# A change to a kernel

A Trainium2 kernel in Tile. Each change is traced through the code before it is run; then its result is given, and at the end why.

## The inputs

From the reference program:

~~~python
D_MODEL = 1024
BATCH = 1
SEQ = 256
DEPTH = 2
GRID_W = 64
CTX_LEN = 256
HEAD_DIM = 64
A_HEADS = (D_MODEL // HEAD_DIM) // 2
A_KV_HEADS = 2
A_WIDTH = A_HEADS * HEAD_DIM
B_HEADS = (D_MODEL // HEAD_DIM) // 2
B_WIDTH = B_HEADS * HEAD_DIM
DECAY_LORA = 64
ICLR_LORA = 64
GATE_LORA = 128
C_HEADS = D_MODEL // HEAD_DIM
C_KV_HEADS = 4
C_WIDTH = C_HEADS * HEAD_DIM
WINDOW = 128
Q_BLOCK = 128
D_FF = 2816
N_MOD = 9
ROPE_THETA = 10000.0
EPS = 1e-6
GN_EPS = 64e-5
NEG_BIG = -1e30
A_COLS = A_WIDTH + 2 * A_KV_HEADS * HEAD_DIM
A_SPLITS = (A_WIDTH, A_WIDTH + A_KV_HEADS * HEAD_DIM)
RWKV_COLS = 3 * B_WIDTH + 2 * DECAY_LORA + 2 * ICLR_LORA + GATE_LORA
RWKV_SPLITS = (B_WIDTH, 2 * B_WIDTH, 3 * B_WIDTH, 3 * B_WIDTH + 2 * DECAY_LORA,
               3 * B_WIDTH + 2 * DECAY_LORA + 2 * ICLR_LORA)
EVEN_COLS = A_COLS + RWKV_COLS
ODD_COLS = C_WIDTH + 2 * C_KV_HEADS * HEAD_DIM
ODD_SPLITS = (C_WIDTH, C_WIDTH + C_KV_HEADS * HEAD_DIM)
ATTN_QBLOCK = 128
def setup_inputs(seed=0):
    out = dict(first_inputs(seed))
    for name, value in second_inputs(seed + 1).items():
        if name != "x":
            out[name + "_2"] = value
    return out
def setup_inputs(seed=0):
    import zlib
    import numpy as np
    out = dict(_drawn_inputs(seed))
    spreads = {}
    factors = {'q_gain': 8.0,
     'k_gain': 8.0,
     'rwkv_w2': 4.206,
     'rwkv_k_k': 6.811,
     'rwkv_k_a': 4.948,
     'rwkv_gn_w': 8.0,
     'rwkv_gn_b': 8.0,
     'sink': 8.0,
     'l0_norm_2': 5.519,
     'l0_b_mod_2': 3.897,
     'l0_mla_q_norm_2': 8.0,
     'l0_mla_w_uq_2': 4.408,
     'l0_mla_kv_norm_2': 8.0,
     'l0_mlstm_conv_b_2': 64.0,
     'l0_mlstm_b_i_2': 63.922,
     'l0_mlstm_norm_2': 6.803,
     'l1_norm_2': 3.949,
     'l1_b_mod_2': 4.035,
     'l1_gla_norm_2': 8.0,
     'l1_na_rpb_2': 8.0}
    for name, (base, spread) in spreads.items():
        noise = np.random.default_rng([zlib.crc32(name.encode()), seed]).standard_normal(out[name].shape)
        drawn = base * np.exp(spread * noise) if base else spread * noise
        out[name] = __import__('jax').numpy.asarray(drawn.astype(out[name].dtype))
    for name, factor in factors.items():
        out[name] = (out[name] * factor).astype(out[name].dtype)
    return out
~~~

## The kernel

This version passes the check below. Parts that the changes do not touch are left out, as marked.

~~~python
# ... lines 1 to 4 stand in the diff
from concourse import mybir
F32 = mybir.dt.float32
F32R = mybir.dt.float32r
AF = mybir.ActivationFunctionType
ALU = mybir.AluOpType
AX = mybir.AxisListType
PSUM = bass.MemoryType.PSUM
D = 1024
KD = 8
# ... lines 14 to 16 left out
LAT = slice(0, 256)
CTX = slice(256, 512)
BOTH = slice(0, 512)
def weave(*gens):
    gens = [g if isinstance(g, tuple) else (g, 1) for g in gens]
    while gens:
        for g in list(gens):
            for _ in range(g[1]):
                try:
                    next(g[0])
# ... lines 27 to 32 stand in the diff
            return
        yield
class Net:
    def __init__(self, es, tc, ins, out):
        self.es, self.tc, self.nc = es, tc, tc.nc
# ... lines 38 to 43 left out
        self.hp = p("h", 1)
        self.rings, self.n_ring, self.turn = [(p("ring", 1, side="right"), 3, 3)], 0, {}
# ... lines 46 to 50 left out
        self.par = {}
        small, at = self.load(self.const, "small"), 0
# ... lines 53 to 58 left out
        self.X = self.res.tile([128, KD, 512], F32, name="X")
# ... lines 60 to 63 left out
        self.one = self.const.tile([128, 1], F32, name="one")
# ... lines 65 to 74 left out
        for k, src in (("a", "c_a"), ("b", "c_b")):
# ... lines 76 to 81 left out
        t = pool.tile(list(a.shape), F32, tag="c_" + name, name="c_" + name)
        self.nc.sync.dma_start(t, a)
        self.par[name] = t
        return t
    def ring(self, es, raw, split):
        self.n_ring += 1
        self.rings.append((es.enter_context(self.tc.tile_pool(name=f"ring{self.n_ring}", bufs=1, side="right")), raw, split))
# ... lines 89 to 91 left out
        pool, raw, split = self.rings[n % len(self.rings)]
# ... lines 93 to 98 left out
    def wload(self, w, r0, kt, c0, n):
        nc = self.nc
        _, raw = self.wraw(w[r0:r0 + kt * 128, c0:c0 + n].rearrange("(k p) n -> p k n", p=128), kt, n)
        hi, lo = self.wtile("wh", F32R), self.wtile("wl", F32R)
        nc.scalar.copy(hi[:, : kt * n], raw)
        nc.vector.tensor_tensor(lo[:, : kt * n], raw, hi[:, : kt * n].bitcast(F32), ALU.subtract)
        r = lambda t: t[:, : kt * n].rearrange("p (k n) -> p k n", n=n)
        return r(hi), r(lo)
    def mm3(self, ps, a, b, first, last):
        mm = self.nc.tensor.matmul
# ... lines 109 to 115 stand in the diff
            nb = min(step, ncols - b)
            wh, wl = self.wload(w, r0, kt, c0 + b, nb)
            for s in range(0, nb, 128):
                ns = min(128, nb - s)
                q = self.psa.tile([128, 512], F32, tag="a", name="ps_pr")
                for k in range(kt):
# ... lines 122 to 127 stand in the diff
        hi, lo = h
        for s, _ in segs:
            for (wh, wl), q, m, done in tiles:
                for k in range(KD):
# ... lines 132 to 138 stand in the diff
        for k0 in range(0, kt, step):
            wh, wl = self.wload(w, k0 * 128, step, c0, ncols)
            for t in toks:
                if k0 == 0:
                    q[t] = self.psa.tile([128, 512], F32, tag="a", name="ps_pt")
                sl = slice(t * 128, t * 128 + 128)
                for k in range(k0, k0 + step):
# ... lines 146 to 151 stand in the diff
        nch_all = w.shape[1] // 512
        for g in range((nch_all + 3) // 4):
# ... lines 154 to 196 left out
            for j in (2 * g, 2 * g + 1):
                if j in fixes:
                    mul, add = fixes[j]
                    v = M[:, :, j * 8:(j + 1) * 8]
                    nc.vector.tensor_scalar(v, v, float(mul), float(add), ALU.mult, ALU.add)
# ... lines 202 to 210 stand in the diff
        self.psx = p("psx", x) if x else None
    def tick(self, n=1, left=99):
        for _ in range(n):
# ... lines 214 to 223 left out
    def rstd(self, src, ngroups, ones, ntok, eps, dst, psp=None, scale=1.0):
        nc = self.nc
        nt = ntok // 128
        ps = psp("ps_ss") if psp else self.psn.tile([128, 512], F32, tag="n", name="ps_ss")
# ... lines 228 to 230 left out
        nc.scalar.activation(dst, v, AF.Sqrt, bias=eps, scale=scale)
# ... lines 232 to 234 left out
    def stats(self, X, seg, bank=None):
        nc, pool = self.nc, self.normp
        bank = bank or (lambda name: self.psn.tile([128, 512], F32, tag="n", name=name))
# ... lines 238 to 247 left out
        ps = bank("ps_nb")
# ... lines 249 to 252 left out
    def ahead(self, seg, bank=None):
        self.early[seg.start] = self.stats(self.X, seg, bank)
    def split(self, hi, lo, src, eh, el):
        nc = self.nc
        if eh == "a":
            nc.scalar.copy(hi, src)
        elif eh == "v":
            nc.vector.tensor_copy(hi, src)
        else:
            nc.gpsimd.tensor_scalar(hi, src, 1.0, None, ALU.mult)
        (nc.gpsimd if el == "p" else nc.vector).tensor_tensor(lo, src, hi.bitcast(F32), ALU.subtract)
    def modulated(self, mod, segs):
        hi, lo, post = mod
# ... lines 266 to 273 left out
        hi, lo = h[:, 0], h[:, 1]
# ... lines 275 to 279 left out
                t = self.normp.tile([128, 256], F32, tag="nt", name="nt", bufs=4)
# ... lines 281 to 290 left out
        nc, p, X = self.nc, self.normp, self.X
        g = self.par["gains"][:, 0:8]
        hi, lo, post = mod
# ... lines 294 to 304 left out
        ps = self.psn.tile([128, 512], F32, tag="n", name="ps_ss")
# ... lines 306 to 323 left out
        nc.vector.tensor_tensor(gg, g, self.M["s0"][:, 0, 8:16], ALU.mult)
# ... lines 325 to 329 left out
    def residual(self, ps, m, name, j, segs, X=None):
        X = self.X if X is None else X
        for s, i in segs:
            x = X[:, m, s]
            self.nc.vector.scalar_tensor_tensor(x, ps[:, s], self.M[name][:, i, j * 8 + m:j * 8 + m + 1], x, ALU.mult, ALU.add)
    def ffn(self, l, f, name, j, segs, ticks, before=lambda: None, tail=lambda: None):
# ... lines 336 to 406 left out
    def even_mixer(self, segs, ring):
        nc, tc = self.nc, self.tc
        w = self.i["even_w_in"]
        with ExitStack() as es:
            front = p = es.enter_context(tc.tile_pool(name="em", bufs=1))
# ... lines 412 to 429 left out
            kt, vt = (p.tile([128, 4, 512], F32, tag=n, name=n) for n in ("kt", "vt"))
# ... lines 431 to 442 left out
            with e2:
# ... lines 444 to 457 left out
                    def f(m, ps):
                        d = dst[m]
                        sq = pp.tile([128, 512], F32, tag="t", name="qsq", bufs=2)
                        nc.scalar.activation(sq, ps, AF.Square)
                        r = pp.tile([128, 4, 2], F32, tag="qr", name="qr", bufs=2)
                        self.rstd(sq, 2, self.par["head64"], 512, self.eps[:, 0:1], r)
                        raw = pp.tile([128, 512], F32, tag="t2", name="qraw", bufs=2)
                        nc.scalar.activation(raw, ps, AF.Copy, scale=gain)
                        rb = self.psx.tile([128, 512], F32, tag="x", name="ps_qr")
                        self.bcast_heads(pp, rb, r)
                        nc.vector.tensor_tensor(d, raw, rb, ALU.mult)
                        self.rope1(d[:, :256], LAT)
# ... lines 470 to 483 left out
                self.proj(h, w, 768, 512, 512, lambda m, ps: shift(m, ps, rt[:, m]))
                self.proj(h, w, 1792, 512, 512, lambda m, ps: shift(8 + m, ps, vt[:, m]))
                nc.vector.tensor_copy(kb[64:128], ka[0:64])
# ... lines 487 to 499 stand in the diff
        nt = r.shape[1]
        rb = pool.tile([128, nt, 2, 64], F32, tag=tag, name="rb", bufs=1)
        self.nc.vector.tensor_copy(rb, r.unsqueeze(3).to_broadcast([128, nt, 2, 64]))
        for t in range(nt):
            self.nc.tensor.transpose(ps[:, t * 128:(t + 1) * 128], rb[:, t].rearrange("p g e -> p (g e)"), self.ident)
    def attend(self, p, pss, pst, pso, heads, q0s, n, q, k, v, scale, out, pre=None, sink=None, ahead=2, reverse=False, ring=True):
        nc = self.nc
        nk, nq = n // 128, len(q0s) * 128
        units = [(m, par, b) for m in heads for par in range(2) for b in range(len(q0s))]
        E, PT = {}, {}
# ... lines 510 to 557 left out
                values(units[j][0])
            yield
# ... lines 560 to 566 stand in the diff
        for st, n0, nk in ((0, 0, 4), (1, 256, 2)):
            yield from self.attend(
# ... lines 569 to 573 left out
    def rwkv(self, es, er, front, rt, kt, vt, lora, kkr, E, attention, out):
        nc, tc = self.nc, self.tc
        pr, lw, mk = self.par["em_par"], self.par["em_lora"], self.par["em_mask"]
# ... lines 577 to 585 left out
        T = lambda name, shape, bufs=1: p.tile(shape, F32, tag=name, name=name, bufs=bufs)
        ARw = self.hp.tile([128, 2, 4, 16, 2, 32], F32, tag="h", name="ARw")
        spare = [self.wtile(tag, F32) for tag in ("wr", "wh", "wl") for _ in range(3)]
        BKw = [[spare[4 * d + m].rearrange("p (c a t) -> p c a t", a=2, t=32) for m in range(4)] for d in range(2)]
        ZT, ZM = spare[8][:, 256:512], spare[8][:, 512:1024].rearrange("p (x c) -> p x c", x=2)
# ... lines 591 to 595 left out
            half = pf.tile([128, 1], F32, name="half")
# ... lines 597 to 653 left out
        with ExitStack() as e2:
            pf = e2.enter_context(tc.tile_pool(name="rwf", bufs=1))
# ... lines 656 to 664 left out
        half = [slice(64 * x, 64 * x + 64) for x in range(2)]
        Q = lambda b: slice(32 * b, 32 * b + 32)
        VS = [T(f"VS{i}", [128, 2, 2, 4, 64]) for i in range(4)]
# ... lines 668 to 674 stand in the diff
                    nc.tensor.transpose(tr[:, m * 128:m * 128 + 128], vt[:, m, sl], self.ident)
                nc.scalar.copy(vt[:, :, sl], tr.rearrange("p (m f) -> p m f", m=4))
                if i:
                    yield
        def prepare(J, U):
            AR = U["AR"] = T("AR", [128, 2, 2, 2, 4, 64], 2)
            TM = U["TM"] = T("TM", [128, 2, 2, 4, 64], 2)
            Z = U["Z"] = T("Z", [128, 2, 4, 32], 2)
# ... lines 683 to 693 left out
            N = spare[8][:, 0:256].rearrange("p (d m t) -> p d m t", d=2, m=4)
            for k in range(2):
                for par in range(2):
# ... lines 697 to 706 stand in the diff
                    rw = half[1 - par]
                    nc.vector.tensor_tensor(AR[rw, par, k], Gv[k][rw], mgm[rw].unsqueeze(2).to_broadcast([64, 2, 4, 64]), ALU.mult)
                yield
            for d in range(2):
# ... lines 711 to 723 left out
                for par in range(2):
# ... lines 725 to 728 left out
                    e = (e[:, :, ::-1] if d else e).unsqueeze(3).to_broadcast([64, 4, 2, 64])
# ... lines 730 to 736 stand in the diff
                    for b in range(4):
# ... lines 738 to 759 left out
        order = [(d, m, par) for m in range(4) for par in range(2) for d in range(2)]
        def chain(J, U):
            AR, TM, Z = (U[n] for n in ("AR", "TM", "Z"))
            c = C0(J)
            for i in range(2):
# ... lines 765 to 778 left out
                for d, m, par in order:
                    b = qz(par, ks[d])
                    nc.tensor.matmul(up[Q(b), m], Z[Q(b), d, m], rs[Q(b), m], start=True, stop=True, tile_position=(32 * b, 32 * b))
                for d in range(2):
# ... lines 783 to 794 stand in the diff
                        nc.vector.tensor_tensor(Sn[rw, par], se[rw], Sv[rw], ALU.add)
# ... lines 796 to 808 left out
        def readout(sel, banks):
            flat = lambda t: t.rearrange("p m t -> p (m t)")
            like = lambda t, v: t.rearrange("p m (a t) -> p m a t", a=v.shape[2])
            banks = list(banks)
            def Q(name):
                banks.append(banks.pop(0))
                return P(banks[-1], name)
            rv, kv = sel(rt), sel(kt)
            gv = sel(lora[2].unsqueeze(1))[:, 0]
            yc = Q("ps_yc")
            nc.tensor.matmul(yc, self.par["centre"], rv, start=True, stop=True)
            sq, ycs = T("ysq", [128, 4, 128]), T("ycs", [128, 4, 128])
            nc.scalar.activation(flat(sq), yc, AF.Square)
            nc.vector.tensor_copy(flat(ycs), yc)
            yield
            r = T("yr", [128, 4, 2])
            self.rstd(flat(sq), 2, self.par["head64"], 512, self.eps[:, 1:2], r, Q)
            yield
            rb = Q("ps_yr")
            self.bcast_heads(p, rb, r, "ysq")
            nc.vector.tensor_tensor(flat(ycs), flat(ycs), rb, ALU.mult)
            b = Q("ps_g2")
            for m in range(4):
                nc.tensor.matmul(b[:, m * 128:m * 128 + 128], g2[:, m * 128:m * 128 + 128], gv, start=True, stop=True)
            yield
            for m in range(4):
                if m % 2:
                    nc.scalar.activation(ycs[:, m], ycs[:, m], AF.Identity, scale=gn_w[:, m:m + 1], bias=gn_b[:, m:m + 1])
                else:
                    nc.vector.tensor_scalar(ycs[:, m], ycs[:, m], gn_w[:, m:m + 1], gn_b[:, m:m + 1], ALU.mult, ALU.add)
            nc.vector.tensor_tensor(like(ycs, rv), like(ycs, rv), kv, ALU.add)
            nc.vector.tensor_tensor(rv, like(ycs, rv), like(b.rearrange("p (m t) -> p m t", m=4), rv), ALU.mult)
            yield
        span = lambda t0: lambda t: t[:, :, t0:t0 + 128].unsqueeze(2)
        ends = lambda t: t[:, :, 0:256].rearrange("p m (a t) -> p m a t", a=4)[:, :, 0::3]
        U = {}
        weave(turn_v(), prepare(0, U))
        for J in range(7):
# ... lines 847 to 850 left out
            weave(*g)
            U = Un
# ... lines 853 to 860 stand in the diff
        n = toks.stop - toks.start
        sw = self.psx.tile([128, 512], F32, tag="x", name="ps_sw")
        nc.tensor.matmul(sw[:, :n], self.par["swap"], d, start=True, stop=True)
        t = self.normp.tile([128, 256], F32, tag="nt", name="qsw", bufs=4)[:, :n]
# ... lines 865 to 914 left out
    def mla_mlstm(self, segs):
        nc, tc = self.nc, self.tc
        w = self.i["l0_w_in_2"]
        with ExitStack() as es:
            front = p = es.enter_context(tc.tile_pool(name="s0", bufs=1))
# ... lines 920 to 936 left out
            with ExitStack() as e2:
# ... lines 938 to 1006 left out
                mv = p.tile([128, 4, 4, 129], F32, tag="mv", name="mv")
                mo = p.tile([128, 4, 512], F32, tag="mo", name="mo")
# ... lines 1009 to 1018 left out
                self.proj(h, w, 2736, 1024, 512, lambda m, ps: nc.scalar.activation(z[m], ps, AF.Silu))
            with ExitStack() as e2:
# ... lines 1021 to 1030 stand in the diff
                pa, *ps = self.attn_pools(e2, 2, 1, 1)
                yield from attention(pa, ps)
            halves.append(out(es))
            yield from until(halves[0], "late")
        weave(first(), scan)
        weave(halves[0])
# ... lines 1037 to 1049 left out
        ps = self.psx.tile([128, 512], F32, tag="x", name="ps_rp")
        r = slice(64, 96)
        nc.tensor.matmul(ps[r, :256], self.par["perm2"][r], d[r, :256], start=True, stop=True, tile_position=(64, 64))
        t = self.normp.tile([128, 256], F32, tag="nt", name="rp", bufs=4)
# ... lines 1054 to 1060 left out
        ig, b, Gl = gt["ig"], gt["b"], gt["Gl"]
# ... lines 1062 to 1076 left out
        half = (slice(0, 32), slice(32, 64))
# ... lines 1078 to 1096 left out
        pb = self.psx.tile([128, 512], F32, tag="x", name="ps_gb")
# ... lines 1098 to 1112 left out
    def mla(self, pa, ps, q, k, va, z):
        nc = self.nc
        for st, n0, nk in ((1, 256, 2), (0, 0, 4)):
            def out(m, o):
                zs = z[m][:, st * 256:st * 256 + 256]
                nc.vector.tensor_tensor(zs, o, zs, ALU.mult)
            yield from self.attend(pa, *ps, range(4), (st * 256, st * 256 + 128), nk * 128,
                                   lambda h, q0: q[h][:, q0:q0 + 128], lambda h: k[h][:, n0:512],
                                   lambda h, j: va[:, j + (4 - nk), h * 64:h * 64 + 64], 96 ** -0.5, out)
# ... lines 1122 to 1125 left out
        psg = es.enter_context(tc.tile_pool(name="mlg", bufs=1, space=PSUM))
        psh = es.enter_context(tc.tile_pool(name="mlh", bufs=1, space=PSUM))
        self.spare = lambda name: pss.tile([128, 512], F32, tag="s", name=name)
        T = lambda name, shape, bufs=1: p.tile(shape, F32, tag=name, name=name, bufs=bufs)
# ... lines 1130 to 1176 left out
                u, sq = (self.normp.tile([128, 256], F32, tag="nt", name="u", bufs=4)[:, :128] for _ in range(2))
# ... lines 1178 to 1193 left out
    def gla_na(self, segs):
        nc, tc = self.nc, self.tc
        w = self.i["l1_w_in_2"]
        with ExitStack() as es:
            front = p = es.enter_context(tc.tile_pool(name="s1", bufs=1))
# ... lines 1199 to 1207 left out
            gq = [T(f"gq{h}", [128, 256]) for h in range(4)]
            gk = [T(f"gk{h}", [128, 512]) for h in range(4)]
            ls = [T(f"ls{h}", [128, 512]) for h in range(4)]
            gv, nv = T("gv", [128, 4, 512]), p.tile([128, 4, 512], F32, tag="nv", name="nv")
# ... lines 1212 to 1221 stand in the diff
                        for par in range(2):
                            d = dst[2 * m + par]
                            rw = slice(64 * par, 64 * par + 64)
                            nc.scalar.activation(d[0:64], ps[rw, :n], AF.Copy, scale=scale)
# ... lines 1226 to 1233 stand in the diff
                    self.mm3(ps[:64], [wh[:, kk], wl[:, kk]], [h[0][:, kk], h[1][:, kk]], kk == 0, kk == KD - 1)
# ... lines 1235 to 1250 left out
                for hd, a in enumerate(e):
                    nc.gpsimd.tensor_tensor(ls[hd], ls[hd], a, ALU.subtract)
# ... lines 1253 to 1277 stand in the diff
        def pre(s, h, b):
            sv = s[:, 0:256].rearrange("p (r c) -> p r c", r=4)
            nc.vector.tensor_tensor(sv, sv, nb[:, h, 2 - 2 * b:6 - 2 * b], ALU.add)
        def out(m, o):
            nc.vector.tensor_tensor(z[4 + m], o, z[4 + m], ALU.mult)
        yield from self.attend(pa, *ps, range(4), (0, 128), 512, lambda h, q0: nq[h // 2][rows(h), q0:q0 + 128],
                               lambda h: nk[h // 2][rows(h)], lambda h, j: nv[:, j, h * 64:h * 64 + 64], 0.125, out, pre, reverse=True)
    def gla(self, es, front, gq, gk, ls, gv, z, gain):
        nc, tc = self.nc, self.tc
        p = es.enter_context(tc.tile_pool(name="gl", bufs=1))
        psg = es.enter_context(tc.tile_pool(name="glg", bufs=3, space=PSUM))
        pso = es.enter_context(tc.tile_pool(name="glo", bufs=1, space=PSUM))
# ... lines 1290 to 1308 stand in the diff
            B = T("B", [128, 2])
# ... lines 1310 to 1317 left out
            c = T("c", [128, 256])
# ... lines 1319 to 1330 stand in the diff
                (nc.gpsimd if l % 2 else nc.vector).tensor_tensor(
                    v(D[:, l]), v(b), v(bs)[:, :, n - 1:n].to_broadcast([128, 128 // n, 2 * n]), ALU.subtract)
# ... lines 1333 to 1352 left out
            for l in range(7):
                n = 1 << l
# ... lines 1355 to 1368 stand in the diff
            nc.vector.tensor_tensor(qe, gq[h], E[:, 0], ALU.mult)
            nc.vector.tensor_scalar(qe[0:64, 128:256], qe[0:64, 128:256], B16[0:64, 0:1], None, ALU.mult)
# ... lines 1371 to 1407 stand in the diff
                self.bcast(rb[:, t * 128:(t + 1) * 128], r[:, t])
            nc.vector.tensor_tensor(z[h], raw, rb[:, :256], ALU.mult)
            yield
    def out_proj(self, name, src, w, mod, j, segs):
        nc, tc = self.nc, self.tc
        n = sum(s.stop - s.start for s, _ in segs)
        with ExitStack() as e2:
            pp = e2.enter_context(tc.tile_pool(name=name, bufs=1))
# ... lines 1416 to 1418 left out
            for m in range(8):
                self.split(oh[:, m], ol[:, m], src[m], "a" if m % 2 else "v", "p" if m % 3 == 2 else "v")
# ... lines 1421 to 1427 stand in the diff
            for k in ks:
                hi[k], lo[k] = place(k)
                self.split(hi[k], lo[k], src[k], "a" if k % 2 else "v", "v")
        def part(ks, ms, first):
            for m2 in ms[::2]:
                wh, wl = self.wload(w, ks[0] * 128, 4, m2 * 128, 256)
                for m in (m2, m2 + 1):
                    if first:
                        q[m] = self.psa.tile([128, 512], F32, tag="a", name="ps_pr")
                    sl = slice(128 * (m - m2), 128 * (m - m2) + 128)
                    for i, k in enumerate(ks):
                        self.mm3(q[m][:, :n], [wh[:, i, sl], wl[:, i, sl]], [hi[k], lo[k]], first and i == 0, not first and i == 3)
                        if i % 2:
                            yield
                    if not first:
                        self.residual(q[m], m, mod, j, segs)
# ... lines 1444 to 1452 left out
        if end == 6:
# ... lines 1454 to 1457 left out
            for s, i in segs:
                for m in (6, 7):
                    sl = slice(128 * (m - 6), 128 * (m - 6) + 128)
                    for x, k in enumerate(ks):
                        wh, wl = ws[x // 4]
                        self.mm3(q[m][:, s], [wh[:, x % 4, sl], wl[:, x % 4, sl]], [hi[k][:, s], lo[k][:, s]], x == 0, x == 7)
                    self.residual(q[m], m, mod, j, [(s, i)])
# ... lines 1465 to 1470 stand in the diff
        fs = {1: (1, 1)}
        segs = [(LAT, 0), (CTX, 1)]
        m0 = self.mod_steps("0", self.i["w_mod"][0], fx)
        def first():
# ... lines 1475 to 1480 left out
                      self.mod_steps("s0", self.i["l0_w_mod_2"], fs, "l0_norm"), self.mod_steps("s1", self.i["l1_w_mod_2"], fs, "l1_norm")]
        ahead = lambda: self.ahead(LAT)
# ... lines 1483 to 1522 left out
        dst = self.X[:, :, LAT]
# ... lines 1524 to 1533 left out
                t = self.normp.tile([128, 256], F32, tag="nt", name="nt", bufs=4)
# ... lines 1535 to 1540 left out
def layout(I):
    A = {}
    f = lambda a: np.ascontiguousarray(np.asarray(a))
    col = lambda a: np.asarray(a).reshape(-1, 128).T
# ... lines 1545 to 1564 left out
    pos = np.arange(256)
# ... lines 1566 to 1575 left out
    s_, t_ = np.arange(32)[:, None], np.arange(32)[None, :]
# ... lines 1577 to 1581 left out
    mask = np.tile(np.concatenate(tri + lev + [s_ == t_], axis=1).astype(np.float32), (4, 1)).reshape(2, 2, 32, -1)
# ... lines 1583 to 1587 left out
    p_, j_ = np.arange(128)[:, None], np.arange(128)[None, :]
# ... lines 1589 to 1622 left out
    ws = np.zeros((1024, 64), np.float32)
    for d in range(2):
# ... lines 1625 to 1632 stand in the diff
    A["na_mask"] = np.where((kc >= c0) & (kc < c0 + 16), np.float32(0), np.float32(-1e31))
    for k in ("l1_w_in_2", "l1_w_out_2", "l1_na_rpb_2", "l0_w_in_2", "l0_mla_w_uq_2", "l0_mla_w_ukv_2", "l0_w_out_2"):
        A[k] = f(I[k])
    for k in ("w_mod", "ffn_in", "ffn_out", "l0_w_mod_2", "l1_w_mod_2"):
        A[k] = f(I[k])
# ... lines 1638 to 1650 left out
~~~

## The check

Each version is built for the chip and then run in the instruction-level simulator with its race detector on. The run must end, and the outputs must be finite and agree with the reference within bounds. A version can fail by a data race, a semaphore race, a deadlock, NaN or inf, wrong values, a read of memory that it has not written, or a refusal by the build. The simulator fills memory that was never written with NaN and refuses most reads of bytes that still belong to an earlier tile. Tile gives a tile its slot at its first write; tiles of one tag take their slots in the order in which the code first writes them, while other ready work may be reordered; a deadlock over slots is found when the kernel is built.

## Change 1, to the kernel above

~~~diff
--- before.py
+++ after.py
@@ -1,4 +1,5 @@
 from contextlib import ExitStack
+from itertools import zip_longest
 import numpy as np
 import concourse.bass as bass
 import concourse.tile as tile
@@ -27,6 +28,11 @@
                 except StopIteration:
                     gens.remove(g)
                     break
+def weave_first(gen, *gens):
+    for _ in gen:
+        for g, n in gens:
+            for _ in range(n):
+                next(g, None)
 def until(gen, mark):
     for x in gen:
         if x == mark:
@@ -109,7 +115,13 @@
         mm(ps, a[0], b[0], start=first, stop=False)
         mm(ps, a[0], b[1], start=False, stop=False)
         mm(ps, a[1], b[0], start=False, stop=last)
-    def proj(self, h, w, c0, ncols, n, done, r0=0, kt=KD, tok=slice(0, 512)):
+    def proj(self, *a, **kw):
+        for _ in self.proj_steps(*a, **kw):
+            pass
+    def proj_t(self, *a, **kw):
+        for _ in self.proj_t_steps(*a, **kw):
+            pass
+    def proj_steps(self, h, w, c0, ncols, n, done, r0=0, kt=KD, tok=slice(0, 512)):
         hi, lo = h
         step = 1024 // kt // 128 * 128
         for b in range(0, ncols, step):
@@ -122,6 +134,7 @@
                     self.mm3(q[:ns, :n], [wh[:, k, s:s + ns], wl[:, k, s:s + ns]], [hi[:, k, tok], lo[:, k, tok]],
                              k == 0, k == kt - 1)
                 done((b + s) // 128, q)
+                yield
     def fetch(self, items):
         return [(self.wload(w, 0, KD, c0, 128), self.psa.tile([128, 512], F32, tag="a", name="ps_pr"), m, done) for w, c0, m, done in items]
     def heads(self, h, tiles, segs):
@@ -132,7 +145,7 @@
                     self.mm3(q[:, s], [wh[:, k], wl[:, k]], [hi[:, k, s], lo[:, k, s]], k == 0, k == KD - 1)
                 if s == segs[-1][0]:
                     done(m, q)
-    def proj_t(self, h, w, c0, ncols, toks, done, kt=KD):
+    def proj_t_steps(self, h, w, c0, ncols, toks, done, kt=KD):
         hi, lo = h
         step = min(kt, 1024 // ncols)
         q = {}
@@ -146,6 +159,8 @@
                     self.mm3(q[t][:, :ncols], [hi[:, k, sl], lo[:, k, sl]], [wh[:, k - k0], wl[:, k - k0]], k == 0, k == kt - 1)
                 if k0 + step == kt:
                     done(t, q[t])
+                if t % 2:
+                    yield
     def mod_steps(self, name, w, fixes, gain=None):
         nc = self.nc
         cs = self.cs["b" if name[0] == "s" else "a"]
@@ -202,9 +217,9 @@
                     if gain is not None:
                         nc.vector.tensor_tensor(v, v, self.par[gain].unsqueeze(1).to_broadcast([128, 2, 8]), ALU.mult)
             yield g
-    def psum(self, es, a, n=1, m=1, x=0):
+    def psum(self, es, a, n=1, m=1, x=0, side="left"):
         self.n_ring += 1
-        p = lambda name, b: es.enter_context(self.tc.tile_pool(name=f"{name}{self.n_ring}", bufs=b, space=PSUM))
+        p = lambda name, b: es.enter_context(self.tc.tile_pool(name=f"{name}{self.n_ring}", bufs=b, space=PSUM, side=side))
         self.psa = p("psa", a) if a else None
         self.psn = p("psn", n) if n else None
         self.psm = p("psm", m) if m else None
@@ -487,13 +502,10 @@
                 nc.vector.tensor_copy(kb[0:64], ka[64:128])
             ring.close()
             def out(e3, pb):
-                parts = []
-                def place(k):
-                    if k % 4 == 0:
-                        parts.append([pool.tile([128, 4, 512], F32R, tag=tag, name=f"o{n}", bufs=b)
-                                      for n, pool, tag, b in (("h", front, "kt" if k else "vt", 1), ("l", pb, "AR", 2))])
-                    return [t[:, k % 4] for t in parts[-1]]
-                return self.out_halves(e3, qt + [rt[:, m] for m in range(4)], place, range(4), self.i["even_w_out"], "0", 5, segs, lambda: self.ahead(LAT, self.spare))
+                R = lambda pool, tag, n, bufs=1: pool.tile([128, 4, n], F32R, tag=tag, name="o" + tag, bufs=bufs)
+                place = {0: lambda: (R(front, "vt", 512), R(pb, "AR", 512, 2)), 1: lambda: (R(pb, "VS0", 256), R(pb, "VS1", 256)),
+                         2: lambda: (R(front, "kt", 256), R(pb, "AR", 256, 2))}
+                return self.out_split(e3, qt + [rt[:, m] for m in range(4)], place, self.i["even_w_out"], "0", 5, lambda: self.ahead(LAT, self.spare))
             with ExitStack() as e3:
                 self.rwkv(e3, er, front, rt, kt, vt, lora, kkr, E, lambda e2: self.global_attention(*self.attn_pools(e2, 2, 2, 1), qt, ka, kb, va), out)
     def bcast_heads(self, pool, ps, r, tag="rb"):
@@ -560,7 +572,8 @@
     def attn_pools(self, es, ns, nt, no):
         self.n_ring += 1
         p = lambda name, b, **kw: es.enter_context(self.tc.tile_pool(name=f"{name}{self.n_ring}", bufs=b, **kw))
-        return p("at", 1), p("ats", ns, space=PSUM), p("att", nt, space=PSUM), p("ato", no, space=PSUM)
+        q = lambda name, b: p(name, b, space=PSUM, side="right")
+        return p("at", 1), q("ats", ns), q("att", nt), q("ato", no)
     def global_attention(self, p, pss, pst, pso, qt, ka, kb, va):
         nc = self.nc
         rows = lambda h: slice(64 * (h % 2), 64 * (h % 2) + 64)
@@ -668,7 +681,7 @@
         qz = lambda par, k: 2 * par + k
         def turn_v():
             for i, t in enumerate((2, 3, 0, 1)):
-                (nc.gpsimd if i % 2 else nc.vector).memset(VS[i], 0.0)
+                nc.vector.memset(VS[i], 0.0)
                 sl = slice(128 * t, 128 * t + 128)
                 tr = P("t" if i % 2 else "c", "ps_v")
                 for m in range(4):
@@ -697,10 +710,10 @@
                     (nc.scalar.copy if par else nc.vector.tensor_copy)(N[Q(qz(par, k))], Gv[k][Q(3 - 2 * par), :, :, 0:32])
             f = lambda t: t.rearrange("p d m t -> p (d m t)")
             def masked(l):
-                nb = T("Nb", [128, 2, 4, 32])
+                nb = T(f"N{l}", [128, 2, 4, 32])
                 nc.gpsimd.tensor_tensor(nb, N, lev[:, l].unsqueeze(2).to_broadcast([128, 2, 4, 32]), ALU.mult)
                 return nb
-            n1 = masked(0)
+            n1, *nbs = (masked(l) for l in range(3))
             nc.vector.tensor_tensor(ZM[:, 0].rearrange("p (x t) -> p x t", t=32), eye.unsqueeze(1).to_broadcast([128, 8, 32]), n1.rearrange("p d m t -> p (d m) t"), ALU.subtract)
             for k in range(2):
                 for par in range(2):
@@ -730,7 +743,7 @@
                     nc.vector.tensor_tensor(o, i0, e, ALU.mult)
                 yield
             for l in (1, 2):
-                nb = f(masked(l))
+                nb = f(nbs[l - 1])
                 WX = [P("w", "ps_w", 2) for _ in range(2)]
                 cols = [slice(128 * d, 128 * d + 128) for d in range(2)]
                 def each(d, out, lhsT, rhs):
@@ -783,12 +796,12 @@
                     for par in range(2):
                         (nc.scalar.copy if par else nc.vector.tensor_copy)(S[Q(3 - 2 * par), par, d], up[Q(qz(par, ks[d]))])
                 yield
-                for d, m, par in order:
+                for d, m, par in order if pos < 15 else ():
                     h = half[1 - par]
                     nc.tensor.matmul(Sv[half[par], d, m], TM[h, ks[d], d, m], S[h, par, d, m], start=True, stop=True, tile_position=(64 * (1 - par), 64 * par))
-                if pos:
+                if 0 < pos < 15:
                     se = T("se", [128, 2, 4, 64])
-                for par in range(2):
+                for par in range(2) if pos < 15 else ():
                     rw = half[par]
                     if pos:
                         nc.gpsimd.tensor_tensor(se[rw], S[rw, par], EC[rw, :, :, pos:pos + 1].to_broadcast([64, 2, 4, 64]), ALU.mult)
@@ -853,8 +866,10 @@
         ew.close()
         self.spare = lambda name: P("t", name)
         g = out(es, p)
-        weave(chain(7, U), readout(span(64), "t"), until(g, "late"))
-        weave(readout(ends, ("t", "c", "s0", "s1")))
+        def ending():
+            yield from zip_longest(chain(7, U), readout(span(64), "t"))
+            yield from readout(ends, ("t", "c", "s0", "s1"))
+        weave(ending(), (until(g, "late"), 2))
         weave(g)
     def rope1(self, d, toks):
         nc = self.nc
@@ -1021,10 +1036,10 @@
                 def out(e2):
                     hi, lo = ([p.tile([128, 512], F32R, tag=f"{n}{m}", name=f"o{n}{m}") for m in range(8)] for n in "qk")
                     return self.out_halves(e2, z, lambda k: (hi[k], lo[k]), range(4), self.i["l0_w_out_2"], "s0", 2, segs, lambda: self.ahead(LAT, self.spare))
-                self.beside(e2, self.mlstm(e2, front, gt["Gl"], gT, em, off, mqk, mv, mo, z, pr[:, 24:28]),
-                            lambda pa, ps: self.mla(pa, ps, q, k, va, z), out)
+                scan = self.mlstm(e2, front, gt["Gl"], gT, em, off, mqk, mv, mo, z, pr[:, 24:28])
+                next(scan)
+                self.beside(e2, scan, lambda pa, ps: self.mla(pa, ps, q, k, va, z), out)
     def beside(self, es, scan, attention, out):
-        next(scan)
         halves = []
         def first():
             with ExitStack() as e2:
@@ -1212,10 +1227,14 @@
             nq = [T(f"nq{m}", [128, 256]) for m in range(4)]
             nk = [p.tile([128, 512], F32, tag=f"nk{m}", name=f"nk{m}") for m in range(4)]
             nb = T("nb", [128, 8, 6, 64])
+            eo = es.enter_context(ExitStack())
+            self.psum(eo, 4, 0, 0, side="right")
+            psa = self.psa
             with ExitStack() as e2:
                 pp = e2.enter_context(tc.tile_pool(name="s1p", bufs=1))
                 self.ring(e2, 1, 1)
-                self.psum(e2, 5, 1, 0, 2)
+                self.psum(e2, 0, 1, 0, 3)
+                self.psa = psa
                 h = self.modulated(mod, segs)
                 def twice(dst, n, scale):
                     def done(m, ps):
@@ -1226,8 +1245,6 @@
                             nc.vector.tensor_scalar(d[64:128], ps[rw, :n], scale, None, ALU.mult)
                     return done
                 self.proj(h, w, 0, 256, 256, twice(gq, 256, 0.125), tok=LAT)
-                v = lambda t: t.rearrange("p (b q) -> p b q", b=2)
-                self.proj(h, w, 1056, 512, 256, lambda m, ps: nc.vector.tensor_copy(v(nq[m])[:, :, ::-1], v(ps[:, :256])), tok=LAT)
                 wh, wl = self.wload(self.i["l1_w_s"], 0, KD, 0, 64)
                 ps = self.psa.tile([128, 512], F32, tag="a", name="ps_ga")
                 for kk in range(KD):
@@ -1253,25 +1270,32 @@
                 self.proj(h, w, 256, 256, 512, twice(gk, 512, 1.0))
                 for b in range(2):
                     self.proj_t(h, w, 512 + 256 * b, 256, range(4), lambda t, ps: nc.scalar.copy(gv[:, t, 256 * b:256 * b + 256], ps[:, :256]))
-                self.proj(h, w, 2592, 1024, 256, lambda m, ps: nc.scalar.activation(z[m], ps[:, :256], AF.Silu), tok=LAT)
+            def rest():
                 rpb = self.i["l1_na_rpb_2"]
                 for i in range(2):
                     for hd in range(8):
                         src = bass.AP(tensor=rpb.tensor, offset=rpb.offset + hd * 465 + (4 + i) * 31 - 48, ap=[[1, 64], [31, 6], [1, 64]])
                         nc.sync.dma_start(nb[64 * i:64 * i + 64, hd], src)
+                yield from self.proj_steps(h, w, 2592, 1024, 256, lambda m, ps: nc.scalar.activation(z[m], ps[:, :256], AF.Silu), tok=LAT)
+                yield from self.proj_steps(h, w, 1568, 512, 512, lambda m, ps: nc.scalar.copy(nk[m], ps))
                 nc.gpsimd.tensor_scalar(nb, nb, 8.0, None, ALU.mult)
                 nc.gpsimd.tensor_tensor(nb.rearrange("p h r c -> p (h r) c"), nb.rearrange("p h r c -> p (h r) c"),
                                         self.par["na_mask"].unsqueeze(1).to_broadcast([128, 48, 64]), ALU.add)
-                self.proj(h, w, 1568, 512, 512, lambda m, ps: nc.vector.tensor_copy(nk[m], ps))
                 for b in range(2):
-                    self.proj_t(h, w, 2080 + 256 * b, 256, range(4), lambda t, ps: nc.scalar.copy(nv[:, t, 256 * b:256 * b + 256], ps[:, :256]))
+                    yield from self.proj_t_steps(h, w, 2080 + 256 * b, 256, range(4), lambda t, ps: nc.scalar.copy(nv[:, t, 256 * b:256 * b + 256], ps[:, :256]))
+                v = lambda t: t.rearrange("p (b q) -> p b q", b=2)
+                yield from self.proj_steps(h, w, 1056, 512, 256, lambda m, ps: nc.vector.tensor_copy(v(nq[m])[:, :, ::-1], v(ps[:, :256])), tok=LAT)
+                eo.close()
             with ExitStack() as e2:
                 def out(e2):
                     hi = p.tile([128, 8, 256], F32R, tag="nv", name="oh")
                     lo = [p.tile([128, 2, 256], F32R, tag=f"nk{m}", name=f"ol{m}") for m in range(4)]
                     return self.out_halves(e2, z, lambda k: (hi[:, k], lo[k // 2][:, k % 2]), range(4, 8),
                                            self.i["l1_w_out_2"], "s1", 2, segs[:1])
-                self.beside(e2, self.gla(e2, front, gq, gk, ls, gv, z, pr[:, 0:4]), lambda pa, ps: self.neighbours(pa, ps, nq, nk, nv, nb, z), out)
+                scan = self.gla(e2, front, gq, gk, ls, gv, z, pr[:, 0:4])
+                next(scan)
+                weave_first(rest(), (scan, 2))
+                self.beside(e2, scan, lambda pa, ps: self.neighbours(pa, ps, nq, nk, nv, nb, z), out)
     def neighbours(self, pa, ps, nq, nk, nv, nb, z):
         nc = self.nc
         rows = lambda h: slice(64 * (h % 2), 64 * (h % 2) + 64)
@@ -1290,19 +1314,18 @@
         T = lambda name, shape, bufs=1: p.tile(shape, F32, tag=name, name=name, bufs=bufs)
         half = (slice(0, 64), slice(64, 128))
         tau = 1 / 16
-        one = T("one", [128, 256])
-        nc.gpsimd.memset(one, 1.0)
+        one = self.one
         reset = T("reset", [128, 2, 128])
         nc.gpsimd.memset(reset, 1.0)
         nc.gpsimd.memset(reset[0:64, :, 0:1], 0.0)
         nc.gpsimd.memset(reset[64:128, :, 127:128], 0.0)
         reset = reset.rearrange("p k t -> p (k t)")
-        mask = self.par["l1_mask"].rearrange("p (l t) -> p l t", t=128)
-        big = self.hp.tile([128, 32, 256], F32, tag="h", name="QK")
-        Q, K = ([big[:, 8 * i + l] for l in range(7)] for i in range(2))
-        Q7, K7 = big[:, 7], big[:, 15]
-        for i in range(16):
-            nc.gpsimd.memset(big[:, i], 0.0)
+        mask = self.par["l1_mask"].rearrange("p (l t) -> p l t", t=32)
+        quad = lambda q: slice(32 * q, 32 * q + 32)
+        QK = T("QK", [128, 10, 256])
+        Q, K = ([QK[:, 5 * i + l] for l in range(5)] for i in range(2))
+        for i in range(10):
+            nc.gpsimd.memset(QK[:, i], 0.0)
         yield
         for h in range(4):
             b, bs = T("b", [128, 256]), T("bs", [128, 256])
@@ -1319,12 +1342,12 @@
             nc.gpsimd.memset(c[0:64, 255:256], 0.0)
             nc.gpsimd.memset(c[64:128, 0:1], 0.0)
             lc = ls[h][:, 256:512]
-            nc.vector.tensor_tensor_scan(c[0:64, 0:255][:, ::-1], one[0:64, 0:255], lc[0:64, 1:256][:, ::-1], 0.0, ALU.mult, ALU.add)
-            nc.vector.tensor_tensor_scan(c[64:128, 1:256], one[64:128, 0:255], lc[64:128, 0:255], 0.0, ALU.mult, ALU.add)
+            nc.vector.tensor_tensor_scan(c[0:64, 0:255][:, ::-1], one[0:64].to_broadcast([64, 255]), lc[0:64, 1:256][:, ::-1], 0.0, ALU.mult, ALU.add)
+            nc.vector.tensor_tensor_scan(c[64:128, 1:256], one[64:128].to_broadcast([64, 255]), lc[64:128, 0:255], 0.0, ALU.mult, ALU.add)
             nc.scalar.activation(c, c, AF.Exp, scale=tau)
             nc.vector.tensor_tensor(c, c, gk[h][:, 256:512], ALU.mult)
             yield
-            D = big[:, 16 + 7 * (h % 2):23 + 7 * (h % 2)]
+            D = T("D", [128, 7, 256])
             for l in range(7):
                 n = 1 << l
                 v = lambda t: t.rearrange("p (k t) -> p k t", t=2 * n)
@@ -1355,14 +1378,16 @@
                 for d in range(2):
                     v = lambda t: t[half[d]].rearrange("p (k u t) -> p k u t", u=2, t=n)
                     eq, ek = (nc.vector, nc.gpsimd) if l % 3 == 2 else (nc.vector, nc.vector)
-                    eq.tensor_tensor(v(Q[l])[:, :, 1 - d], v(gq[h])[:, :, 1 - d], v(D[:, l])[:, :, 1 - d], ALU.mult)
-                    ek.tensor_tensor(v(K[l])[:, :, d], v(gk[h][:, 0:256])[:, :, d], v(D[:, l])[:, :, d], ALU.mult)
+                    Dl = D[:, l]
+                    eq.tensor_tensor(v(Q[l] if l < 5 else Dl)[:, :, 1 - d], v(gq[h])[:, :, 1 - d], v(Dl)[:, :, 1 - d], ALU.mult)
+                    ek.tensor_tensor(v(K[l] if l < 5 else Dl)[:, :, d], v(gk[h][:, 0:256])[:, :, d], v(Dl)[:, :, d], ALU.mult)
                 if l % 2:
                     yield
+            W7 = T("W7", [128, 256])
             for d in range(2):
                 tq, tk = slice(128 * (1 - d), 128 * (1 - d) + 128), slice(128 * d, 128 * d + 128)
-                nc.vector.tensor_tensor(Q7[half[d], tq], gq[h][half[d], tq], E[half[d], 0, tq], ALU.mult)
-                nc.gpsimd.tensor_tensor(K7[half[d], tk], gk[h][half[d], tk], E[half[d], 1, tk], ALU.mult)
+                nc.vector.tensor_tensor(W7[half[d], tq], gq[h][half[d], tq], E[half[d], 0, tq], ALU.mult)
+                nc.gpsimd.tensor_tensor(W7[half[d], tk], gk[h][half[d], tk], E[half[d], 1, tk], ALU.mult)
             B16 = T("B16", [128, 2])
             nc.scalar.activation(B16, B, AF.Exp, scale=tau)
             qe = T("qe", [128, 256])
@@ -1371,37 +1396,55 @@
             nc.vector.tensor_scalar(qe[64:128, 0:128], qe[64:128, 0:128], B16[64:128, 1:2], None, ALU.mult)
             yield
             A = T("A", [128, 2, 256], 2)
-            for l in range(-1, 7):
-                s = psg.tile([128, 512], F32, tag="g", name="ps_gl")
-                sv = s[:, 0:256].rearrange("p (k t) -> p k t", k=2)
+            c_ = psg.tile([128, 512], F32, tag="g", name="ps_gl")
+            cv = c_[:, 0:320].rearrange("p (l k t) -> p l k t", l=5, k=2)
+            for l in range(-1, 4):
+                a, b_ = (gk[h], gq[h]) if l < 0 else (K[l], Q[l])
                 for t in range(2):
-                    ts = slice(t * 128, t * 128 + 128)
-                    a, b_ = (gk[h], gq[h]) if l < 0 else (K[l], Q[l])
-                    nc.tensor.matmul(sv[:, t], a[:, ts], b_[:, ts], start=True, stop=True)
-                dst = A.rearrange("p k (u t) -> p (k u) t", t=128)[:, 0::3]
-                m = mask[:, l + 1:l + 2].to_broadcast([128, 2, 128])
-                if l < 0:
-                    nc.vector.tensor_tensor(dst, sv, m, ALU.mult)
-                else:
-                    nc.vector.copy_predicated(dst, m.bitcast(mybir.dt.uint32), sv)
+                    for q in range(4):
+                        ts = slice(t * 128 + 32 * q, t * 128 + 32 * q + 32)
+                        nc.tensor.matmul(cv[quad(q), l + 1, t], a[:, ts], b_[:, ts], start=True, stop=True, tile_position=(0, 32 * q))
                 if l % 2:
                     yield
+            near = T("near", [128, 5, 2, 32])
+            nc.vector.tensor_tensor(near, cv, mask.unsqueeze(2).to_broadcast([128, 5, 2, 32]), ALU.mult)
+            Ad = T("Ad", [128, 2, 32])
+            nc.vector.tensor_reduce(Ad, near.rearrange("p l k t -> p k t l"), AX.X, ALU.add)
             s = psg.tile([128, 512], F32, tag="g", name="ps_g7")
-            sv = s[:, 0:256].rearrange("p (k t) -> p k t", k=2)
+            sv = s.rearrange("p (k t) -> p k t", k=2)
             for t in range(2):
-                nc.tensor.matmul(sv[:, t], K7[:, t * 128:t * 128 + 128], Q7[:, 128 - t * 128:256 - t * 128], start=True, stop=True)
-            nc.vector.tensor_copy(A[:, 0, 128:256], sv[:, 0])
-            nc.scalar.copy(A[:, 1, 0:128], sv[:, 1])
+                for q in range(4):
+                    ts = slice(t * 128 + 32 * q, t * 128 + 32 * q + 32)
+                    nc.tensor.matmul(sv[quad(q), t, ts], K[4][:, ts], Q[4][:, ts], start=True, stop=True, tile_position=(0, 32 * q))
+            for n in (32, 64):
+                l = 5 if n == 32 else 6
+                for t in range(2):
+                    for q in range(0, 128, 2 * n):
+                        for d in range(2):
+                            sl, tl = (slice(t * 128 + q + n * x, t * 128 + q + n * x + n) for x in (d, 1 - d))
+                            r = q + n * d
+                            nc.tensor.matmul(sv[r:r + n, t, tl], D[half[d], l, sl], D[half[d], l, tl], start=True, stop=True, tile_position=(64 * d, r))
+            for d in range(2):
+                dst = c_[:, 320:448] if d else sv[:, 0, 128:256]
+                nc.tensor.matmul(dst, W7[half[d], 128 * d:128 * d + 128], W7[half[d], 128 - 128 * d:256 - 128 * d], start=True, stop=True, tile_position=(64 * d, 0))
+            Af = A.rearrange("p k t -> p (k t)")
+            nc.scalar.copy(Af[:, 0:256], s[:, 0:256])
+            nc.scalar.copy(Af[:, 256:384], c_[:, 320:448])
+            nc.scalar.copy(Af[:, 384:512], s[:, 384:512])
+            for q in range(4):
+                dst = A.rearrange("p k (u t) -> p (k u) t", t=128)[quad(q), 0::3, quad(q)]
+                (nc.gpsimd if q % 2 else nc.vector).tensor_tensor(dst, dst, Ad[quad(q)], ALU.add)
+            yield
             o = pso.tile([128, 512], F32, tag="o", name="ps_go")
             for t in range(2):
                 nc.tensor.matmul(o[:, :256], gv[:, t, h * 128:h * 128 + 128], A[:, t], start=t == 0, stop=False)
             nc.tensor.matmul(o[:, :256], Ss, qe, start=False, stop=True)
             yield
-            sq = T("sq", [128, 256])
+            sq = T("t7", [128, 256])
             nc.scalar.activation(sq, o[:, :256], AF.Square)
             r = T("r", [128, 2, 1])
             self.rstd(sq, 1, self.par["mean1024"], 256, self.eps[:, 0:1], r, lambda n: psg.tile([128, 512], F32, tag="g", name=n), scale=8.0)
-            raw = T("raw", [128, 256])
+            raw = T("c", [128, 256])
             nc.vector.scalar_tensor_tensor(raw, o[:, :256], gain[:, h:h + 1], z[h], ALU.mult, ALU.mult)
             rb = psg.tile([128, 512], F32, tag="g", name="ps_gb")
             for t in range(2):
@@ -1421,7 +1464,7 @@
             self.proj((oh, ol), w, 0, D, n, lambda m, ps: self.residual(ps, m, mod, j, segs), tok=slice(0, n))
     def out_halves(self, es, src, place, early, w, mod, j, segs, tail=lambda: None):
         n = sum(s.stop - s.start for s, _ in segs)
-        self.psum(es, 4, 0, 0)
+        self.psum(es, 4, 0, 0, side="right")
         late = [k for k in range(KD) if k not in early]
         q, hi, lo = {}, {}, {}
         def prepare(ks):
@@ -1465,6 +1508,55 @@
                 if s == LAT:
                     tail()
                 yield
+    def out_split(self, es, src, place, w, mod, j, tail):
+        self.psum(es, 4, 0, 0)
+        hi, lo = {}, {}
+        def prepare(z, ks, toks):
+            h, l = place[z]()
+            for k in ks:
+                a, b = h[:, k % 4], l[:, k % 4]
+                self.split(a, b, src[k][:, toks], "a" if k % 2 else "v", "p" if z == 1 else "v")
+                for s in (LAT, CTX):
+                    if toks in (s, BOTH):
+                        t = s if toks == BOTH else slice(0, 256)
+                        hi[k, s.start], lo[k, s.start] = a[:, t], b[:, t]
+        def part(q, s, weights, ks, first, last):
+            for n, k in enumerate(ks):
+                self.mm3(q[:, s], weights[k], [hi[k, s.start], lo[k, s.start]], first and n == 0, last and n == len(ks) - 1)
+                if n % 2:
+                    yield
+        bank = lambda: self.psa.tile([128, 512], F32, tag="a", name="ps_pr")
+        cut = lambda t, ks, c: {k: [x[:, i, c] for x in t] for i, k in enumerate(ks)}
+        col = lambda m: slice(128 * m, 128 * m + 128)
+        tall = lambda m: cut(self.wload(w, 0, KD, 128 * m, 128), range(8), col(0))
+        lat, ctx = (LAT, 0), (CTX, 1)
+        prepare(0, range(4), BOTH)
+        yield
+        t = self.wload(w, 0, 4, 0, 256)
+        q = [bank() for _ in range(2)]
+        for m in range(2):
+            yield from part(q[m], LAT, cut(t, range(4), col(m)), range(4), True, False)
+        prepare(1, range(4, 8), CTX)
+        for m in range(5):
+            b, t = bank(), tall(m)
+            yield from part(b, CTX, t, range(8), True, True)
+            self.residual(b, m, mod, j, [ctx])
+        yield "late"
+        prepare(2, range(4, 8), LAT)
+        t = self.wload(w, 512, 4, 0, 256)
+        for m in range(2):
+            yield from part(q[m], LAT, cut(t, range(4, 8), col(m)), range(4, 8), False, True)
+            self.residual(q[m], m, mod, j, [lat])
+        rest = {}
+        for m in range(2, 8):
+            b, t = rest[m] = bank(), tall(m)
+            yield from part(b, LAT, t, range(8), True, True)
+            self.residual(b, m, mod, j, [lat])
+        tail()
+        for m in range(5, 8):
+            b, t = rest[m]
+            yield from part(b, CTX, t, range(8), True, True)
+            self.residual(b, m, mod, j, [ctx])
     def run(self, upto=99, frm=0):
         nc = self.nc
         fx = {1: (1, 1), 4: (1, 1), 7: (1, 1), 2: (0.5, 0), 8: (0.5, 0)}
@@ -1625,8 +1717,8 @@
         gw[32 * d:32 * d + 16, :, 64 * d:64 * d + 64] = np.asarray(I["l1_gla_w_gate_2"])[d].reshape(16, 4, 64)
         ws[:, 32 * d:32 * d + 16] = np.asarray(I["l1_w_in_2"])[:, 1024 + 16 * d:1040 + 16 * d]
     A["l1_gate"], A["l1_w_s"] = gw.reshape(64, 512), ws
-    m = [p_ == j_] + [((p_ >> l) != (j_ >> l)) & ((p_ >> l + 1) == (j_ >> l + 1)) for l in range(7)]
-    A["l1_mask"] = f(np.concatenate(m, axis=1).astype(np.float32))
+    m = [s_ == t_] + [((s_ >> l) != (t_ >> l)) & ((s_ >> l + 1) == (t_ >> l + 1)) for l in range(4)]
+    A["l1_mask"] = f(np.tile(np.concatenate(m, axis=1).astype(np.float32), (4, 1)))
     A["anti"] = f(np.eye(128, dtype=np.float32)[::-1])
     qc, kc = 63 - np.arange(128)[:, None] % 64, np.arange(64)[None, :]
     c0 = np.clip(qc - 8, 0, 48)
~~~

### Trace

1. Hunks in order.
 - `weave_first`, `zip_longest`: new drivers.
 - `proj` and `proj_t` become drains of generators.
 - `psum` gains `side`; attention PSUM pools and `out_halves` move to the right.
 - Even mixer: `out_split` with tags vt, AR, VS0, VS1, kt.
 - `turn_v`: memsets all on VectorE. `masked`: tags N0, N1, N2.
 - `chain`: no state update at pos 15. Ending: one generator beside `until(g, "late")` at rate 2.
 - `beside`: `next(scan)` moves to its callers.
 - `gla_na`: psa on the right, `rest()` interleaved with the scan.
 - `gla`: QK of 10 rows, single D, W7, quadrant matmuls, near, Ad, new mask, tags t7 and c reused.

2. Generator wrappers. `proj` exhausts `proj_steps`, so old callers emit the same stream. In `proj_t_steps` with ncols 256, step is 4, k0 is 0 and 4, and t = 0..3 yields at t = 1 and 3. `q[t]` holds four banks across the yields, and psa has four. No other psa user runs between the yields, because `gla` uses its own psg and pso.

3. PSUM count in `gla_na`. During the front there are psa 4 on the right, psn 1 and psx 3 on the left: 8. `self.psum(e2, 0, 1, 0, 3)` sets psa to None, and `self.psa = psa` restores it. At `next(scan)` the left is empty, then glg 3 plus glo 1 make 4, with 4 on the right. `eo.close()` pops psa before `attn_pools(e2, 2, 1, 1)` takes 4 on the right; those close before `out_halves` takes 4 on the right. Never above 8, and each side pops its top.

4. Does the scan read z before `rest` writes it? `weave_first` takes rest's first yield, after `done` for m=0 has written z[0]; then two scan steps. After four rest yields z[0..3] exist and eight scan steps have run. Each head yields in many places before `scalar_tensor_tensor(raw, ..., z[h])`: after c, at l = 1, 3, 5, after qe, at l = -1, 1, 3, after A, after o. So z[0] is read after more than eight steps. rest yields 8+4+8+4 = 24 times; whatever of the scan is left goes to `beside`, and an exhausted one is harmless there.

5. Does h survive? The old `big` took tag "h" in hp, where modulated output plausibly lives. QK now comes from the "gl" pool, so nothing displaces h while `rest` reads it. The SBUF growth is about 10 KiB for QK, 7 for D, 1 for W7, 1.25 for near, 0.25 for Ad, less `one` (1), sq and raw, and less 3.4 in the mask. The total cannot be formed from printed lines.

6. Level coverage in `gla`. For l = 0..4, Q[l] and K[l] keep zeroed blocks outside the written halves, from the memsets of `QK[:, i]`, i = 0..9. For l = 5, 6 half d of D[:, l] gets q·D in u = 1-d and k·D in u = d: disjoint, and every element is covered once. W7 likewise: d=0 has k in 0:128 and q in 128:256; d=1 the reverse.

7. Near part. cv is c_[:, 0:320], 5·2·32. Loop l = -1..3 fills all five; each q writes its quadrant with tile_position (0, 32q). The mask is 5·32 = 160 columns, matching `t=32`. Could mask multiply hit inf·0, where `copy_predicated` did not? The factors D are decays from a block boundary; the exponent lines are left out, but each level's D is used on exactly the same elements as before, so masked entries are products of the same finite operands. The reduce over l gives [128, 2, 32].

8. Far part, by hand. n=32, t=0, q=0, d=0: keys 0:32, queries 32:64, output partitions 0:32. d=1: keys 32:64, queries 0:32, partitions 32:64. q=64 gives r = 64, 96. n=64: r = 0 and 64. K[4] by quadrant fills the 32×32 diagonal blocks; its own zeros blank the 16×16 diagonals. For t=1 the columns are 128 + the same, in sv[:, 1]. So s[:, 0:128] and s[:, 384:512] are complete, W7 d=0 fills s[:, 128:256], and d=1 fills c_[:, 320:448], which goes to Af[:, 256:384], i.e. keys of tile 1, queries 0:128. s[:, 256:384] is unwritten and unread.

9. Row tiles in one bank. Does a collision arise? The Trainium skill's PSUM page says two TensorE writes from different row tiles of one tiling mode into one bank × quadrant collide. In the 64×32 mode row tile 0 uses quadrants 0 and 2, row tile 64 quadrants 1 and 3. In the 64×64 mode row 0 uses 0-1, row 64 uses 2-3. In the 64×128 mode d=0 goes to s and d=1 to c_. Within each mode they stay apart. Across modes W7 d=0 (row 0) writes s quadrants 2-3 just after the 64×64 row-64 write; the Trainium skill does not say how a mode switch behaves. This stays a small risk. Start flags clear bits only, and no group here accumulates.

10. A: ScalarE fills it, then quadrant adds touch A[quad, 0::3, quad], 32×2×32, matching Ad. GpSimdE touches SBUF only. The scan operand `one[0:64].to_broadcast([64, 255])` is self.one, [128, 1]; its fill is left out, as are any uses of `one` or `v` in omitted lines.

11. Reused tags. c's product has its consumers in lines 1319 to 1352, before raw is first written. t7 is also declared in omitted lines. Single-slot D makes head h+1 wait for head h's matmuls, which depend on nothing later.

12. `out_split` buffers. AR is 2048 fp32, 8192 bytes; R(512) is 4·512·4 = 8192. It takes the slot not held by U of J=7. VS0 holds 1024 fp32, R(256) the same. VS is used in turn by pos % 4: chain 7 is at pos 14, 15, on VS[2] and VS[3], and the write of Sn, VS[0], at pos 15 is gone, so VS[0], VS[1] are free. vt was an early destination before too. The third AR and kt come after "late", when `ending` is exhausted, so AR of J=7 and kv have no later reader.

13. `out_split` data. Is rt[:, CTX] final when prepare(1) reads it? span(64) covers 64:192 and ends cover 0:64 and 192:256, all latents; the context must be finished in the loop, in lines partly left out. LAT of rt is read only in prepare(2). Trips: q[0], q[1] hold two banks; context m=0..4 use the other two in turn. Late: m=2..7 latents, with 5, 6, 7 keeping three banks and three wh/wl slots; m=7 finds the third slot, and no load follows. The second start in the same bank comes after the latent residual is issued; Tile orders it by bank. X: latents 0..7, context 0..4 then 5..7, each once.

14. Gate for the earlier residual: j=5 is finished with j=4 in g=2, which the mixer's modulation already needs. Tail reads X LAT after all eight residuals.

15. Chain at pos 15: Sv and Sn would feed pos 16, which does not exist. `se` at 0 < pos < 15 matches `if pos`. Masks: l = 0, 1, 2 give n1, nbs[0], nbs[1], and nbs[l-1] for l = 1, 2 is right; 2 KiB more.

16. Weighing: no certain fault is met. Remaining risks are space in "gl" beside h, omitted uses of `one`, and the mode switch in bank s. The riskiest new access is the far matmuls into s and c_, closed by `dst = c_[:, 320:448] if d else sv[:, 0, 128:256]`, which separates the row tiles. The forecast is a pass.

Verdict before the run: it passes the check (chance of passing: 78 in 100).

### Result

The version passed the check.

## Why change 1 passed

A near version read memory that it had not written, or went out of bounds:

~~~text
RuntimeError: Attempt to read data for sbuf tensor z0_22606 (id: 2441) accessed memory that's potentially conflicting with
  - uh_18483 (line 365, 
~~~

From that version to this one:

~~~diff
--- before.py
+++ after.py
@@ -1277,4 +1277,5 @@
                         src = bass.AP(tensor=rpb.tensor, offset=rpb.offset + hd * 465 + (4 + i) * 31 - 48, ap=[[1, 64], [31, 6], [1, 64]])
                         nc.sync.dma_start(nb[64 * i:64 * i + 64, hd], src)
+                yield from self.proj_steps(h, w, 2592, 1024, 256, lambda m, ps: nc.scalar.activation(z[m], ps[:, :256], AF.Silu), tok=LAT)
                 yield from self.proj_steps(h, w, 1568, 512, 512, lambda m, ps: nc.scalar.copy(nk[m], ps))
                 nc.gpsimd.tensor_scalar(nb, nb, 8.0, None, ALU.mult)
@@ -1283,5 +1284,4 @@
                 for b in range(2):
                     yield from self.proj_t_steps(h, w, 2080 + 256 * b, 256, range(4), lambda t, ps: nc.scalar.copy(nv[:, t, 256 * b:256 * b + 256], ps[:, :256]))
-                yield from self.proj_steps(h, w, 2592, 1024, 256, lambda m, ps: nc.scalar.activation(z[m], ps[:, :256], AF.Silu), tok=LAT)
                 v = lambda t: t.rearrange("p (b q) -> p b q", b=2)
                 yield from self.proj_steps(h, w, 1056, 512, 256, lambda m, ps: nc.vector.tensor_copy(v(nq[m])[:, :, ::-1], v(ps[:, :256])), tok=LAT)
~~~

The easiest place to break is the order of the first write and first read of `z[h]`. `weave_first(rest(), (scan, 2))` issues two scan steps per `rest()` yield, and `gla` reads `z[h]` in `nc.vector.scalar_tensor_tensor(raw, ..., z[h], ...)`.

The printed yields put ten in a head before that read, so head 0 reads `z[0]` about eleven steps in; omitted lines may add a few. In this version the 2592 projection comes first in `rest()`. `done` writes `z[0]` before the first yield, and `z[3]` before the fourth, so every read follows its write in code order.

In the near version the nk projection (4 yields) and two nv projections (4 yields each) come first. That is 12 yields, or 24 scan steps, before the Silu writes `z[0]`. Head 0 has by then read it. The message names exactly this: a read of `z0_22606` conflicting with `uh_18483`, an earlier tile whose bytes `z0` had not yet taken by a write. The reading instruction is not shown, so the `z[h]` read is the likely one.

The rule comes from the check and the message: a tile takes its slot at its first write, and Tile's dependency tracking cannot supply a write that the code issues after the read. The kernel before the change wrote all of `z` before the scan began.

The trace in hindsight. The forecast was right. Step 4 decided it: `z[0]` is written before the first two scan steps, and its read comes more than eight steps later. Recounted, the printed yields before the read are ten, and `rest()` yields 8+4+8+4 = 24 times. Step 16 ranked the far matmuls above the `z` order, although the near version failed at the `z` order.

Steps 5, 7, 10, 11 and 13 leaned on left-out lines: total space, the exponents in D, the fill of `self.one`, other uses of `t7`, and the wh/wl slots. The pass settles these for the simulator. The PE mode switch in step 9 is not run on a chip.

To carry over. When projections are turned into a generator interleaved with their consumer at a fixed rate, count the producer's yields before each tile's first write and the consumer's steps before its first read, and check that the write is issued first in code order.
